# A change to a kernel

A Trainium2 kernel in raw Bass. Each change is traced through the code before it is run; then its result is given, and at the end why.

## The inputs

From the reference program:

~~~python
D_MODEL = 1024
BATCH = 1
SEQ = 512
DEPTH = 2
N_A = DEPTH // 2
N_B = DEPTH - N_A
H_A = 4
DK_A = D_MODEL // H_A
DV_A = 2 * DK_A
WIDTH_A = H_A * DV_A
CHUNK = 128
ROPE_BASE_A = 10000.0
H_B = 16
QK_NOPE = 128
QK_ROPE = 64
V_HEAD = 128
Q_LORA = 768
KV_LORA = 512
WIDTH_B = H_B * V_HEAD
Q_BLOCK = 128
ROPE_BASE_B = 10000.0
IN_A = H_A * DK_A * 2 + WIDTH_A + WIDTH_A
IN_B = Q_LORA + WIDTH_B
DEEPNORM_ALPHA = (2.0 * DEPTH) ** 0.25
DEEPNORM_BETA = (8.0 * DEPTH) ** -0.25
DEPTH_2 = 1
MIX_WIDTH = D_MODEL
POOL_WIDTH = MIX_WIDTH // 2
POOL_WINDOWS = (2, 4, 8, 16)
N_POOL_GROUPS = len(POOL_WINDOWS)
POOL_GROUP = POOL_WIDTH // N_POOL_GROUPS
NA_WIDTH = MIX_WIDTH - POOL_WIDTH
NA_HEAD_DIM = 64
NA_HEADS = NA_WIDTH // NA_HEAD_DIM
GRID_W = 64
WIN_ROWS = 8
WIN_COLS = 16
COL_BLOCK = 16
COL_BAND = 2 * WIN_COLS
N_COL_BLOCKS = GRID_W // COL_BLOCK
D_FF = 4 * D_MODEL
IN_WIDTH = POOL_WIDTH + 3 * NA_WIDTH
EPS = 1e-6
_drawn_inputs = setup_inputs
def setup_inputs(seed=0):
    out = dict(first_inputs(seed))
    for name, value in second_inputs(seed + 1).items():
        if name != "x":
            out[name + "_2"] = value
    return out
def setup_inputs(seed=0):
    import zlib
    import numpy as np
    out = dict(_drawn_inputs(seed))
    spreads = {}
    factors = {'b_q_norm': 8.0,
     'kv_norm': 8.0,
     'norm_mix_g_2': 4.723,
     'norm_mlp_g_2': 3.364,
     'final_g_2': 2.868}
    for name, (base, spread) in spreads.items():
        noise = np.random.default_rng([zlib.crc32(name.encode()), seed]).standard_normal(out[name].shape)
        drawn = base * np.exp(spread * noise) if base else spread * noise
        out[name] = __import__('jax').numpy.asarray(drawn.astype(out[name].dtype))
    for name, factor in factors.items():
        out[name] = (out[name] * factor).astype(out[name].dtype)
    return out
~~~

## The kernel

This version passes the check below. Parts that the changes do not touch are left out, as marked.

~~~python
from collections import namedtuple
from contextlib import ExitStack
import numpy as np
import concourse.bass as bass
from concourse import mybir
F32 = mybir.dt.float32
F32R = mybir.dt.float32r
BF16 = mybir.dt.bfloat16
ALU = mybir.AluOpType
ACT = mybir.ActivationFunctionType
AX = mybir.AxisListType.X
P = 128
SEQ = 512
DM = 1024
TT = SEQ // P
KX = DM // P
# ... lines 17 to 19 left out
MASKED = -1e30
HA, DKA, DVA = 4, 256, 512
VT = DVA // P
HB, NOPE, ROPE, VH = 16, 128, 64, 128
QLORA, KVLORA = 768, 512
KQ, KC = QLORA // P, KVLORA // P
PAIRS = HB // 2
SCALE_B = float(NOPE + ROPE) ** -0.5
# ... lines 28 to 39 left out
PAD = 8
# ... lines 41 to 44 left out
PAN = 2048
QK_REST = 320
# ... lines 47 to 51 left out
WO = L0 + 8
UP = WO + 4
END = UP + 16
# ... lines 55 to 59 left out
PK = 4
# ... lines 61 to 64 left out
AO = Seven(2, 0, 0, END, 0, (8, 8, 8, 8), ((0, 1), (2, 3), (4, 5), (6, 7), (0, 1), (2, 3), (6, 7)))
BO = Seven(2, 14, 14, END + 8, 8, (36, 36, 36, 36), ((2, 3), (4, 5), (6, 7), (0, 1), (2, 3), (4, 5), (6, 7)))
# ... lines 67 to 70 left out
HALF = SEQ // 2
# ... lines 72 to 74 left out
Q_ORDER = (3, 0, 2, 1)
TURNS = [(0, 3), (0, 0), (0, 2), (0, 1), (1, 3), (1, 2), (1, 1), (2, 3), (2, 2), (3, 3)]
# ... lines 77 to 88 stand in the diff
    order = ((0, 0), (0, 1), (1, 0), (1, 1)) if q == 0 else ((0, 0), (1, 0), (0, 1), (1, 1))
    return tuple((q, kk, c) for kk, c in order)
# ... lines 91 to 103 left out
def program(nc, t, out):
    with ExitStack() as ctx:
# ... lines 106 to 126 left out
        with ExitStack() as h:
            vs_a = sb("vs_a", [P, 2, 2, PK, HALF], F32R, h)
# ... lines 129 to 134 left out
        xhi = sb("xhi", [P, KX, SEQ], F32R)
        xlo = sb("xlo", [P, KX, SEQ], F32R)
        with ExitStack() as h:
            vs_b = sb("vs_b", [P, 2, 2, PK, HALF], F32R, h)
        xres = sb("xres", [P, TT, DM])
# ... lines 140 to 147 left out
        oT = sb("oT", [P, HA * VT, SEQ], F32, first_layer)
# ... lines 149 to 152 left out
            v_hi = sb("v_hi", [P, TT, DVA], F32R, h)
# ... lines 154 to 156 left out
            gate = sb("gate", [P, TT, DVA], F32, h)
            s_hi = sb("s_hi", [P, TRI], F32R, h)
            s_lo = sb("s_lo", [P, TRI], F32R, h)
            decay = sb("decay", [P, SEQ], F32, h)
            rope_a = sb("rope_a", [P, 2, SEQ], F32, h)
            work = sb("work", [P, 4, SEQ], F32, h)
            th = sb("th", [P, 2, DVA], F32, h)
# ... lines 164 to 257 left out
        landed = [sem(f"landed{i}") for i in range(2)]
# ... lines 259 to 262 left out
        f_hi = sem("f_hi")
        f_lo = sem("f_lo")
        half_done = sem("half_done")
        aux = {n: sem(f"ld_{n}") for n in ("x", "const", "decay", "kr", "rows", "rows2", "ropeb", "bias",
                                           "edge", "wp", "static", "grow")}
# ... lines 268 to 286 left out
        a_qk = sem("a_qk")
        a_q32 = sem("a_q32")
        a_qkhi = sem("a_qkhi")
        a_qklo = sem("a_qklo")
        a_vhi = sem("a_vhi")
        a_vlo = sem("a_vlo")
        a_s = sem("a_s")
        a_dec = sem("a_dec")
        a_shi = sem("a_shi")
        a_slo = sem("a_slo")
        a_th = sem("a_th")
        a_gt = sem("a_gt")
# ... lines 299 to 301 left out
        a_on = sem("a_on")
        a_m = sem("a_m")
        a_t = sem("a_t")
        a_ot = sem("a_ot")
# ... lines 306 to 327 left out
        b_kr = sem("b_kr")
# ... lines 329 to 335 stand in the diff
        m_q = sem("m_q")
# ... lines 337 to 386 left out
        t_sum = sem("t_sum")
        t_copy = first[3]
# ... lines 389 to 437 left out
        def seven_parts(st, d):
            if st is DN:
                hi, lo = up_set(d + 2)[1:]
            else:
                hi, lo = ((whi[0], wlo[0]), (whi[1], wlo[1]), (whi_a, wlo_a))[d % 3]
# ... lines 443 to 469 left out
        def sum_panel(st, i, g):
            return t["tsum"][st.sums + st.dq * i + g, :, :]
# ... lines 472 to 476 left out
        def parts(p):
            if p in APART:
                return whi_a, wlo_a
# ... lines 480 to 497 stand in the diff
            return pe.matmul(dst, a_lo, b_hi, start=False, stop=stop, skip_group_check=onto)
        block = ctx.enter_context(nc.Block())
        @block.sync
        def _(sp):
            def load(p, width=PAN, n=0):
                if p >= 2:
                    sp.wait_ge(w_lo, 2 * n + 2 * (p - 1))
                sp.dma_start(stage[p % 2][:, 0:width],
                             t["w"][bass.ds(n + p, 1), :, 0:width].rearrange("a p n -> (a p) n")
                             ).then_inc(landed[p % 2], 16)
            xt_view = xres[:, :, :].rearrange("p t (a n) -> p (t a) n", a=2)
            for c, r in enumerate(FIRST_W):
                sp.dma_start(stage[0][:, r], t["w"][0, :, r]).then_inc(first[c] if c < 4 else a_ld[0], 16)
                if c >= 3:
# ... lines 512 to 540 stand in the diff
                    sp.wait_ge(d_tlo, 2 * (st.at + d - 2))
# ... lines 542 to 551 stand in the diff
                seven_load(AO, d)
            for p in range(B0, M0 - 1):
                if p < B0 + 2:
                    sp.wait_ge(d_tlo, 2 * (AO.at + 13 + p - B0))
# ... lines 556 to 641 left out
        def _(pool):
            def split_lo(p, width=PAN, n=0):
                for s in range(2):
                    pool.wait_ge(w_hi, 2 * n + (MORE + 2 * p + s + 1))
                    r = slice(s * width // 2, (s + 1) * width // 2)
                    hi, lo = parts(p)
                    pool.tensor_tensor(lo[:, r], stage[p % 2][:, r], hi[:, r].bitcast(F32), ALU.subtract
                                       ).then_inc(w_lo, 1)
            def add_to_sum(st, i, g, src, copies, sums):
                pool.wait_ge(t_copy, 16 * (copies + 1))
                if sums:
                    pool.wait_ge(t_sum, 16 * sums)
                pool.dma_start(sum_panel(st, i, g), src, accum_op=ALU.add, max_dma_last_dim=8192).then_inc(t_sum, 16)
            def sum_step(st, i, copies, base):
                k, g = divmod(i, st.dq)
                if k == 0:
                    add_to_sum(st, 0, g, block_panel(st, 2, g), copies[0], 0)
                elif k == 1:
                    add_to_sum(st, 2, g, block_panel(st, 3, g), copies[0], 0)
                elif k == 2:
                    add_to_sum(st, 1, g, sum_panel(st, 0, g), copies[1], base + i)
                else:
                    add_to_sum(st, 3, g, sum_panel(st, 1, g), copies[1], base + i)
            def up_sum(k, g):
                pool.wait_ge(t_copy, 16 * ((12, 20)[k] + 1))
                pool.dma_start(t["usum"][k, g, :, :], t["w"][UP + g, :, 0:PAN], accum_op=ALU.add, max_dma_last_dim=8192
                               ).then_inc(t_sum, 16)
            def weights_lo(st, d):
                hi, lo = seven_parts(st, d)
                for b in range(2):
                    r = slice(b * PAN // 2, (b + 1) * PAN // 2)
                    pool.wait_ge(d_thi, 2 * (st.at + d) + b + 1)
                    pool.tensor_tensor(lo[:, r], seven_stage(st, d)[:, r], hi[:, r].bitcast(F32), ALU.subtract
                                       ).then_inc(d_tlo, 1)
            def operand_lo(st, d):
                hi, lo = operand_parts(st, d)
                pool.wait_ge(d_shi, st.op + d + 1)
                pool.tensor_tensor(lo, operand(st, d), hi.bitcast(F32), ALU.subtract).then_inc(d_slo, 1)
            def head_lo(h, j):
                hi, lo = a_parts(h, j)
# ... lines 682 to 709 stand in the diff
                split_lo(p)
# ... lines 711 to 771 left out
        def _(pe):
# ... lines 773 to 850 left out
            def seven(st, d, blocks, dst=None, c0=0, c1=512, start=False):
                s_hi, s_lo = operand_parts(st, d)
                wh, wl = [w.rearrange("p (k n) -> p k n", k=PK) for w in seven_parts(st, d)]
                f, g = divmod(d, st.dq)
                pe.wait_ge(d_slo, st.op + d + 1)
                for kk in range(PK):
                    if kk % 2 == 0:
                        pe.wait_ge(d_tlo, 2 * (st.at + d) + kk // 2 + 1)
                    for a in blocks:
                        r = slice(a * P, (a + 1) * P)
                        to = bank[st.banks[f][a]][:, c0:c1] if dst is None else dst
# ... lines 862 to 872 left out
            A, B, E, O = bank[0:4], bank[4:8], bank[0::2], bank[1::2]
# ... lines 874 to 876 left out
            def head_need(h, j, late):
                if j in BY_POOL:
                    pe.wait_ge(g_plo, 10 * h + 2 * BY_POOL[j] + 1 + late)
                else:
# ... lines 881 to 898 stand in the diff
                x_hi, x_lo = a_operand(j)
                for kk in range(PK):
                    if kk % 2 == 0:
                        head_need(h, j, kk > 0)
                    for a in range(2):
                        r = slice(a * P, (a + 1) * P)
                        last = split_dots(pe, banks[a][:, :], x_hi[:, kk, r], x_lo[:, kk, r], wh[:, kk, :], wl[:, kk, :],
                                          kk == 0 and not onto, kk == PK - 1, onto)
# ... lines 907 to 943 stand in the diff
                        last = split_dots(pe, B[q][:, :], s_hi[:, r], s_lo[:, r], v_hi[:, kt, :], v_lo[:, kt, :],
                                          kt == 0, kt == q)
# ... lines 946 to 955 stand in the diff
                inner(2, (2,))
                pe.wait_ge(a_vlo, 4 * h + 4)
                inner(3, (2, 3))
            def turn_head(h):
                pe.wait_ge(aux["const"], 48)
# ... lines 961 to 965 left out
            wh, wl = panel(A0, KX)
            for k in range(KX):
                c = (0, 1, 2, 2, 3, 3, 4, 4)[k]
                f = [slice(m * P, (m + 1) * P) for m in range(2)]
# ... lines 970 to 998 stand in the diff
            turn_x(xres, n_x, 0, 0)
            seven(AO, 13, (1,)).then_inc(d_pe, 1)
            turn_x(xres, n_x, 0, 1)
# ... lines 1002 to 1009 left out
            for q in range(TT):
                pe.wait_ge(b_clo, q + 1)
                r = slice(q * P, (q + 1) * P)
                for k in range(KX):
                    if q == 0 and k in (0, 3):
                        pe.wait_ge(w_lo, 2 * (M0 - 1) + 1 + (k > 0))
                    if q == 0 and k == KX - 1:
                        pe.wait_ge(b_wl, 8 * HA + 1)
                    wh, wl = ([w[:, k * QK_REST:(k + 1) * QK_REST] for w in parts(M0 - 1)] if k < KX - 1 else
# ... lines 1019 to 1334 left out
        def _(act):
# ... lines 1336 to 1342 left out
            def copy(dst, src, signal, scale=1.0):
                act.activation(dst, src, ACT.Copy, scale=scale).then_inc(signal, 1)
            def operand_hi(st, d):
                f, g = divmod(d, st.dq)
                if d >= 3:
                    act.wait_ge(d_pe, st.op + d - 2)
                if SUM_OF[f] is not None:
                    act.wait_ge(d_sum, st.sums + (2 * UPN + 8 if st is DN else 0) + st.dq * SUM_OF[f] + g + 1)
                copy(operand_parts(st, d)[0], operand(st, d), d_shi)
# ... lines 1352 to 1381 left out
            def copy_b11():
                for g in range(4):
                    act.dma_start(t["usum"][0, g, :, :], t["w"][UP + 4 + g, :, 0:PAN]).then_inc(t_copy, 16)
            def copy_b22():
                for j in range(8):
                    act.dma_start(t["usum"][1, j // 2, :, 1024 * (j % 2):1024 * (j % 2) + 1024].rearrange(
                        "p (a n) -> p a n", a=2),
                        t["w"][UP + 8 + j, :, 0:PAN].rearrange("p (a n) -> p a n", a=2)[:, :, 0:512]).then_inc(t_copy, 16)
# ... lines 1390 to 1472 left out
            for c, r in enumerate(FIRST_W):
                act.wait_ge(first[c] if c < 4 else a_ld[0], 16)
# ... lines 1475 to 1478 left out
            act.wait_ge(f_hi, 5)
            act.sem_inc(g_hi, 2)
            A, B, E, O = bank[0:4], bank[4:8], bank[0::2], bank[1::2]
            X = bank[0:2]
            def head_hi(h, j, ready, count):
                act.wait_ge(*ready)
# ... lines 1485 to 1508 stand in the diff
                    act.wait_ge(a_q32, 4 * h + (m + 1))
# ... lines 1510 to 1565 stand in the diff
                    act.wait_ge(a_on, 4 * h + q + 1)
                    copy(onorm[:, q, :], onorm[:, q, :], a_sc, small[:, 2, q:q + 1])
            def turned_out(h):
                for j in range(VT):
                    act.wait_ge(a_t, 4 * h + j + 1)
                    copy(oT[:, 4 * h + j, :], B[j][:, :], a_ot)
            for h in range(HA):
# ... lines 1573 to 1579 stand in the diff
                if d == 3:
                    turned_out(HA - 1)
                rounded(AO, d)
            act.activation(eps[:, 2:3], eps[:, 0:1], ACT.Sqrt)
            norms(0, ln=0, scratch=gate[:, :, :].rearrange("p (t a) n -> p t (a n)", a=2), round_=1, next_panel=B0,
                  free=d_pe, free1=d_pe, done=AO.at + 13)
            act.wait_ge(n_x, TT)
            act.dma_start(wkr[:, :], t["wkr"]).then_inc(aux["kr"], 16)
# ... lines 1588 to 1594 stand in the diff
                act.activation(c_tok[:, q, :], E[q][:, :], ACT.Square, accum_out=small[:, 3, q:q + 1]
# ... lines 1596 to 1662 left out
                    def tanh(m):
                        act.wait_ge(m_g, c(2, m + 3))
                        act.wait_ge(m_st[m], 32 * it + (16 * s + 16))
                        act.activation(gt[:, m, :], bank[0][:, :], ACT.Tanh, scale=0.5).then_inc(m_th, 1)
# ... lines 1667 to 1924 left out
        def _(dve):
            own = Own(dve, dv)
            def lo_of(dst, src, hi, signal):
                dve.tensor_tensor(dst, src, hi.bitcast(F32), ALU.subtract).then_inc(signal, 1)
# ... lines 1929 to 2189 left out
            A, B, E, O = bank[0:4], bank[4:8], bank[0::2], bank[1::2]
            dve.wait_ge(aux["const"], 48)
# ... lines 2192 to 2198 stand in the diff
                own.mark(dve.tensor_tensor(work[:, 0, :], b0, cos, ALU.mult))
                own.mark(dve.tensor_tensor(work[:, 1, :], b1, sin, ALU.mult))
# ... lines 2201 to 2203 left out
                dve.tensor_tensor(work[:, 0, :], work[:, 0, :], work[:, 1, :], ALU.subtract).then_inc(a_q32, 1)
                dve.tensor_tensor(work[:, 2, :], work[:, 2, :], work[:, 3, :], ALU.add).then_inc(a_q32, 1)
            def rope_lo(h, a):
                for m in range(2):
                    dve.wait_ge(a_qkhi, 4 * h + (2 * a + m + 1))
                    lo_of(qk_lo[:, 2 * a + m, :], work[:, 2 * m, :], qk_hi[:, 2 * a + m, :], a_qklo)
            def head_lo(h, j, b):
# ... lines 2211 to 2217 stand in the diff
                if i == 0:
                    ins = dve.tensor_tensor(x[0], a21, a22, ALU.add)
# ... lines 2220 to 2225 left out
                ins.then_inc(vs_s, 1)
            def operand_sum_lo(i):
                to = (vs_a, vs_a, vs_b, vs_b)[i][:, i % 2]
                src = gate[:, 0:2, :] if i == 2 else gate[:, 2:4, :]
                dve.wait_ge(vs_h, i + 1)
                lo_of(to[:, 1], src.rearrange("p t (a n) -> p (t a) n", a=2), to[:, 0], vs_l)
            def decays(h, i):
# ... lines 2233 to 2248 stand in the diff
                    operand_sum(0)
                    operand_sum(1)
# ... lines 2251 to 2321 stand in the diff
                    dve.wait_ge(a_o, 4 * h + (q + 1))
                    own.mark(dve.bn_stats(stat[:, q, 0, :], B[q][:, :]))
# ... lines 2324 to 2328 left out
                dve.tensor_scalar(small[:, 0, 0:TT], mv[:, :, 1], LN_EPS, 4.0, ALU.add, ALU.mult).then_inc(a_var, 1)
                dve.wait_ge(a_sd, h + 1)
                dve.reciprocal(small[:, 2, 0:TT], small[:, 1, 0:TT])
                dve.wait_ge(a_gt, 4 * h + 4)
                for q in range(TT):
                    dve.scalar_tensor_tensor(out=onorm[:, q, :], in0=B[q][:, :], scalar=mv[:, q, 0:1],
                                             in1=gate[:, q, :], op0=ALU.subtract, op1=ALU.mult).then_inc(a_on, 1)
            for h in range(HA):
# ... lines 2337 to 2346 stand in the diff
            gathers(AO, 0, 13)
            gathers(AO, 0, 14)
            dve.wait_ge(aux["rows"], 16)
# ... lines 2350 to 2357 left out
            dve.wait_ge(aux["ropeb"], 16 * HA + 16)
            def rotate(src, signal):
# ... lines 2360 to 2365 left out
                dve.tensor_tensor(rtmp[:, 0, :], rtmp[:, 0, :], rtmp[:, 1, :], ALU.add).then_inc(signal, 1)
# ... lines 2367 to 2369 left out
            for q in range(TT):
# ... lines 2371 to 2374 left out
                dve.tensor_scalar(small[:, 0, 4 + q:5 + q], small[:, 0, 4 + q:5 + q], 1.0 / QLORA, RMS_EPS, ALU.mult,
                                  ALU.add).then_inc(b_qms, 1)
# ... lines 2377 to 2381 left out
                dve.tensor_scalar(q_tok[:, q, 512:768], E[q][:, 0:256], small[:, 2, 4 + q:5 + q], None, ALU.mult
                                  ).then_inc(b_qtl, 1)
# ... lines 2384 to 2390 stand in the diff
            dve.wait_ge(b_krhi, 2 * HA + 1)
# ... lines 2392 to 2396 left out
            def pairs(it, last=False):
                for s in range(2):
# ... lines 2399 to 2417 left out
                    def softmax(e):
                        for i, q in enumerate(Q_ORDER):
# ... lines 2420 to 2422 left out
                            dve.tensor_tensor_reduce(bank[4 + q][:, 0:w], bank[4 + q][:, 0:w], mask[:, SEQ - w:],
                                                     scale=-SCALE_B, scalar=-MASKED, op0=ALU.add, op1=ALU.min,
# ... lines 2425 to 2437 left out
                    def gates(m):
                        dve.wait_ge(m_th, c(2, m + 1))
                        dve.scalar_tensor_tensor(out=gt[:, m, :], in0=gt[:, m, :], scalar=1.0, in1=bank[0][:, :],
                                                 op0=ALU.add, op1=ALU.mult).then_inc(m_gt, 1)
# ... lines 2442 to 2706 left out
    both = np.concatenate([b22, b21], 2).reshape(8, 2, P, 1024).transpose(0, 2, 1, 3).reshape(8, P, PAN)
# ... lines 2708 to 2711 left out
    at = 0
# ... lines 2713 to 2772 left out
~~~

## The check

Each version is built for the chip and then run in the instruction-level simulator with its race detector on. The run must end, and the outputs must be finite and agree with the reference within bounds. A version can fail by a data race, a semaphore race, a deadlock, NaN or inf, wrong values, a read of memory that it has not written, or a refusal by the build. The simulator fills memory that was never written with NaN and refuses most reads of bytes that still belong to an earlier tile.

## Change 1, to the kernel above

~~~diff
--- before.py
+++ after.py
@@ -77,12 +77,14 @@
 TRI = 1280
 LAST = ((0, 0), (1, 0), (0, 1), (2, 0), (2, 1), (3, 0), (3, 1))
 SPLITS = 9
-A_PANEL = (0, 1, 2, None, None, None, 5, 3, None)
-BY_POOL = {0: 0, 1: 1, 2: 2, 6: 3, 7: 4}
-BY_DVE = {3: 0, 4: 1, 5: 2, 8: 3}
+AQ, A_B11, AK, A_B21, A_B22, A_T1, A_T2, A_T3, A_T4 = range(9)
+A_B12 = 9
+A_PANEL = {AQ: 0, AK: 1, A_B11: 2, A_B21: 3, A_B12: 4, A_B22: 5}
+BY_POOL = {AQ: 0, A_B11: 1, AK: 2, A_B21: 3, A_B22: 4}
+BY_DVE = {A_T1: 0, A_T2: 1, A_T3: 2, A_T4: 3}
 S_ORDER = (3, 2, 1, 0)
 MORE = 2 * (SPLITS * HA - B0)
-LANDED = (16 * 2 * HA, 16 * 3 * HA)
+LANDED = (16 * 2 * HA, 16 * 2 * HA)
 def products(q, j):
     if (q, j) == (0, 1):
         return ((0, 0, 0), (0, 0, 1), (1, 0, 0), (0, 1, 0), (0, 1, 1), (1, 1, 0), (1, 0, 1), (1, 1, 1))
@@ -329,7 +331,7 @@
         b_kr32 = sem("b_kr32")
         b_krhi = sem("b_krhi")
         b_krlo = sem("b_krlo")
-        a_ld = (*landed, aux["ropeb"])
+        a_ld = (*landed, aux["ropeb"], aux["kr"])
         g_hi, g_plo, g_dlo, g_sum = w_hi, w_lo, b_wl, f_lo
         a_sc, a_c, a_k1 = zeros, b_kr, b_krhi
         vs_s, vs_h, vs_l = b_w, b_cms, b_crs
@@ -480,18 +482,22 @@
             i = (p + sum(p > b for b in APART)) % 2
             return whi[i], wlo[i]
         a_stage = (stage[0][:, 0:PAN], stage[1][:, 0:PAN], oT[:, 12:16, :].rearrange("p a n -> p (a n)"))
-        A_STAGE = (0, 1, 2, 2, 2, 1, 0, 1, 2)
+        A_STAGE = {AQ: 0, A_B22: 0, AK: 1, A_B12: 1, A_T3: 1, A_B11: 2, A_T1: 2, A_T2: 2, A_T4: 2, A_B21: 3}
         kept1 = grow[:, :].rearrange("p (a n) -> p a n", a=2)
         xt_k = xres[:, :, :].rearrange("p t (a n) -> p (t a) n", a=2)
+        def a_staged(h, j):
+            if j == A_B21:
+                return (oT[:, 8:12, :] if h == 0 else gate[:, :, :]).rearrange("p a n -> p (a n)")
+            return a_stage[A_STAGE[j]]
         def a_parts(h, j):
             i = (SPLITS * h + j) % 2
             return whi[i][:, 0:PAN], wlo[i][:, 0:PAN]
         def a_operand(j):
             h, t = slice(0, HALF), slice(HALF, SEQ)
-            return {2: (xhi[:, 0:4, h], xlo[:, 0:4, h]), 3: (vs_a[:, 0, 0], vs_a[:, 0, 1]),
-                    4: (vs_a[:, 1, 0], vs_a[:, 1, 1]), 5: (vs_b[:, 0, 0], vs_b[:, 0, 1]),
-                    6: (vs_b[:, 1, 0], vs_b[:, 1, 1]), 7: (xhi[:, 4:8, h], xlo[:, 4:8, h]),
-                    8: (xhi[:, 4:8, t], xlo[:, 4:8, t])}[j]
+            return {A_B11: (xhi[:, 0:4, h], xlo[:, 0:4, h]), A_T1: (vs_a[:, 0, 0], vs_a[:, 0, 1]),
+                    A_T2: (vs_a[:, 1, 0], vs_a[:, 1, 1]), A_T3: (vs_b[:, 0, 0], vs_b[:, 0, 1]),
+                    A_B22: (vs_b[:, 1, 0], vs_b[:, 1, 1]), A_B21: (xhi[:, 4:8, h], xlo[:, 4:8, h]),
+                    A_T4: (xhi[:, 4:8, t], xlo[:, 4:8, t])}[j]
         def split_dots(pe, dst, a_hi, a_lo, b_hi, b_lo, start, stop, onto=False):
             pe.matmul(dst, a_hi, b_hi, start=start, stop=False, skip_group_check=onto)
             pe.matmul(dst, a_hi, b_lo, start=False, stop=False, skip_group_check=onto)
@@ -512,29 +518,30 @@
                     x = FIRST_X[c]
                     sp.dma_start(xt_view[:, x, :], t["xT"][:, x, :]).then_inc(xt_ld[c], 16)
             def head_load(h, j):
-                p = 6 * h + (4 if j == 3 else A_PANEL[j])
-                i = 1 if j == 3 else A_STAGE[j]
-                sp.dma_start(a_stage[i], t["w"][p, :, 0:PAN]).then_inc(a_ld[i], 16)
+                sp.dma_start(a_staged(h, j), t["w"][6 * h + A_PANEL[j], :, 0:PAN]).then_inc(a_ld[A_STAGE[j]], 16)
             for h in range(HA):
-                if h:
-                    sp.wait_ge(g_plo, 10 * h - 2)
-                    head_load(h, 0)
-                    sp.wait_ge(g_plo, 10 * h)
-                    sp.wait_ge(g_sum, 3 + 4 * h)
-                head_load(h, 1)
-                if h:
-                    sp.wait_ge(g_dlo, 8 * h)
-                head_load(h, 2)
                 if h == 0:
+                    head_load(h, A_B11)
                     sp.dma_start(rope_a[:, :, :], t["rope_a"]).then_inc(aux["const"], 16)
                     sp.dma_start(ident[:, :], t["ident"]).then_inc(aux["const"], 16)
+                    head_load(h, AK)
                     sp.dma_start(cols[:, :], t["cols"]).then_inc(aux["const"], 16)
+                    head_load(h, A_B21)
+                else:
+                    sp.wait_ge(g_plo, 10 * h)
+                    sp.wait_ge(g_sum, 3 + 4 * h - 1)
+                    head_load(h, AQ)
+                    sp.wait_ge(g_dlo, 8 * h - 2)
+                    head_load(h, AK)
+                    sp.wait_ge(g_dlo, 8 * h)
+                    head_load(h, A_B11)
                 sp.wait_ge(g_plo, 10 * h + 2)
-                head_load(h, 6)
-                sp.wait_ge(g_plo, 10 * h + 4)
-                head_load(h, 3)
-                sp.wait_ge(g_dlo, 8 * h + 6)
-                head_load(h, 7)
+                head_load(h, A_B22)
+                if h:
+                    sp.wait_ge(a_on, 4 * h)
+                    head_load(h, A_B21)
+                sp.wait_ge(g_plo, 10 * h + 6)
+                head_load(h, A_B12)
             def seven_load(st, d):
                 f, g = divmod(d, st.dq)
                 if d >= 3:
@@ -542,10 +549,10 @@
                 if g == 0 and SUMMED[f] is not None:
                     sp.wait_ge(t_sum, 16 * st.ready[SUMMED[f]])
                 sp.dma_start(seven_stage(st, d)[:, 0:PAN], seven_panel(st, f, g)).then_inc(d_ld[(st.at + d) % 3], 16)
-            sp.wait_ge(g_plo, 10 * HA - 2)
+            sp.wait_ge(g_plo, 10 * HA)
+            sp.wait_ge(g_sum, 3 + 4 * HA - 1)
             seven_load(AO, 0)
-            sp.wait_ge(g_plo, 10 * HA)
-            sp.wait_ge(g_sum, 3 + 4 * HA)
+            sp.wait_ge(g_dlo, 8 * HA - 2)
             seven_load(AO, 1)
             sp.wait_ge(a_m, 7 * HA)
             for d in range(2, 14):
@@ -682,28 +689,35 @@
                 for b in range(2):
                     r = slice(b * PAN // 2, (b + 1) * PAN // 2)
                     pool.wait_ge(g_hi, 2 * (SPLITS * h + j) + b + 1)
-                    pool.tensor_tensor(lo[:, r], a_stage[A_STAGE[j]][:, r], hi[:, r].bitcast(F32), ALU.subtract
+                    pool.tensor_tensor(lo[:, r], a_staged(h, j)[:, r], hi[:, r].bitcast(F32), ALU.subtract
                                        ).then_inc(g_plo, 1)
             for c, r in enumerate(FIRST_W):
                 pool.wait_ge(f_hi, c + 1)
                 pool.tensor_tensor(wlo[0][:, r], stage[0][:, r], whi[0][:, r].bitcast(F32), ALU.subtract
                                    ).then_inc(g_plo if c >= 3 else f_lo, 1)
-            at = 0
             for h in range(HA):
                 for j in BY_POOL:
-                    if (h, j) == (0, 0):
+                    if (h, j) == (0, AQ):
                         continue
                     head_lo(h, j)
-                    at += 1
-                    if 6 <= at < 10 or 11 <= at < 15:
-                        sum_step(AO, at - 6 if at < 10 else at - 7, (4, 8), 0)
-                    elif 16 <= at < 20:
-                        up_sum(0, at - 16)
+                    if (h, j) == (1, A_B22):
+                        for i in range(4):
+                            sum_step(AO, i, (4, 8), 0)
+                    elif (h, j) == (2, A_B22):
+                        for i in range(2):
+                            add_to_sum(AO, 1, i, sum_panel(AO, 0, i), 8, 4)
+                    elif (h, j) == (3, A_B11):
+                        for i in range(2):
+                            add_to_sum(AO, 3, i, sum_panel(AO, 1, i), 8, 6)
+                    elif (h, j) == (3, A_B22):
+                        pool.wait_ge(t_sum, 16 * 8)
+                        for g in range(4):
+                            up_sum(0, g)
             pool.wait_ge(g_plo, 10 * HA)
             pool.sem_inc(w_lo, 2 * B0 - 10 * HA)
-            weights_lo(AO, 0)
             operand_lo(AO, 0)
             operand_lo(AO, 1)
+            weights_lo(AO, 0)
             weights_lo(AO, 1)
             pool.wait_ge(w_lo, 2 * (B0 + 1))
             for p in range(B0 + 1, M0 - 1):
@@ -881,18 +895,15 @@
                     pe.wait_ge(g_dlo, 8 * h + 2 * BY_DVE[j] + 1 + late)
             def turned_product(h, j):
                 wh, wl = [w.rearrange("p (k n) -> p k n", k=KX) for w in a_parts(h, j)]
-                if h:
-                    if j == 0:
-                        pe.wait_ge(a_vlo, 4 * h - 2)
-                    else:
-                        pe.wait_ge(a_c, 10 * h)
+                if h and j == AK:
+                    pe.wait_ge(a_ot, 4 * h - 2)
                 for m in range(2):
                     c = slice(m * P, (m + 1) * P)
                     for k in range(KX):
                         if m == 0 and k in (0, KX // 2):
                             head_need(h, j, k > 0)
-                        last = split_dots(pe, A[2 * j + m][:, :], wh[:, k, c], wl[:, k, c], xhi[:, k, :], xlo[:, k, :],
-                                          k == 0, k == KX - 1)
+                        last = split_dots(pe, (W if j == AQ else Y)[m][:, :], wh[:, k, c], wl[:, k, c], xhi[:, k, :],
+                                          xlo[:, k, :], k == 0, k == KX - 1)
                     last.then_inc(a_qk, 1)
             def block_product(h, j, banks, onto=False):
                 wh, wl = [w.rearrange("p (k n) -> p k n", k=PK) for w in a_parts(h, j)]
@@ -907,37 +918,33 @@
                 last.then_inc(a_m, 1)
             X, W, Y, Z = bank[0:2], bank[2:4], bank[4:6], bank[6:8]
             def head(h):
-                pe.wait_ge(a_q32, 4 * h + 2)
-                block_product(h, 2, X)
-                if h == 0:
-                    pe.wait_ge(vs_l, 1)
-                else:
+                if h:
+                    pe.wait_ge(a_c, 12 * h)
+                block_product(h, A_B11, X)
+                turned_product(h, AK)
+                pe.wait_ge(a_k1, 2 * h + 2)
+                block_product(h, A_B21, X, True)
+                pe.wait_ge(a_qklo, 4 * h + 4)
+                if h:
                     pe.wait_ge(a_ot, 4 * h)
-                block_product(h, 3, Z)
-                pe.wait_ge(a_qklo, 4 * h + 4)
                 for kt in S_ORDER:
                     for d in range(2):
                         r = slice(kt * P, (kt + 1) * P)
-                        to = (W + Y)[kt][:, 0:SEQ - kt * P]
+                        to = (W + Z)[kt][:, 0:SEQ - kt * P]
                         last = split_dots(pe, to, qk_hi[:, 2 + d, r], qk_lo[:, 2 + d, r],
                                           qk_hi[:, d, kt * P:], qk_lo[:, d, kt * P:], d == 0, d == 1)
                     last.then_inc(a_s, 1)
-                pe.wait_ge(a_dec, 4 * h + 2)
-                if h == 0:
-                    pe.wait_ge(vs_l, 2)
-                block_product(h, 4, Y)
-                pe.wait_ge(a_dec, 4 * h + 4)
-                if h == 0:
-                    pe.wait_ge(vs_l, 3)
-                block_product(h, 5, W)
-                pe.wait_ge(a_c, 10 * h + 4)
+                pe.wait_ge(a_vlo, 4 * h + 2)
                 if h == 0:
                     pe.wait_ge(vs_l, 4)
-                block_product(h, 6, Z)
-                pe.wait_ge(a_k1, 2 * h + 2)
-                block_product(h, 7, X, True)
-                pe.wait_ge(a_c, 10 * h + 6)
-                block_product(h, 8, W, True)
+                block_product(h, A_B22, X)
+                block_product(h, A_T1, Y)
+                pe.wait_ge(a_dec, 4 * h + 2)
+                block_product(h, A_T2, Z)
+                pe.wait_ge(a_dec, 4 * h + 4)
+                block_product(h, A_T3, W)
+                pe.wait_ge(a_c, 12 * h + 6)
+                block_product(h, A_T4, X)
                 def inner(q, kts):
                     for kt in kts:
                         r = slice(KT_AT[kt] + (q - kt) * P, KT_AT[kt] + (q - kt + 1) * P)
@@ -946,10 +953,8 @@
                     if kt == q:
                         last.then_inc(a_o, 1)
                 pe.wait_ge(a_slo, 4 * h + 4)
-                pe.wait_ge(a_vlo, 4 * h + 2)
                 inner(0, (0,))
                 inner(1, (0, 1))
-                pe.wait_ge(a_c, 10 * h + 8)
                 inner(2, (0, 1))
                 inner(3, (0, 1))
                 pe.wait_ge(a_vlo, 4 * h + 3)
@@ -970,29 +975,30 @@
                 pe.wait_ge(f_hi, c + 1)
                 pe.wait_ge(xt_hi, k + 1)
                 for m in range(2):
-                    pe.matmul(A[m][:, :], wh[:, k, f[m]], xhi[:, k, :], start=k == 0, stop=False)
+                    pe.matmul(W[m][:, :], wh[:, k, f[m]], xhi[:, k, :], start=k == 0, stop=False)
                 pe.wait_ge(g_plo if c >= 3 else f_lo, c - 2 if c >= 3 else c + 1)
                 for m in range(2):
-                    pe.matmul(A[m][:, :], wl[:, k, f[m]], xhi[:, k, :], start=False, stop=False)
+                    pe.matmul(W[m][:, :], wl[:, k, f[m]], xhi[:, k, :], start=False, stop=False)
                 pe.wait_ge(xt_lo, k + 1)
                 for m in range(2):
-                    last = pe.matmul(A[m][:, :], wh[:, k, f[m]], xlo[:, k, :], start=False, stop=k == KX - 1)
+                    last = pe.matmul(W[m][:, :], wh[:, k, f[m]], xlo[:, k, :], start=False, stop=k == KX - 1)
                     if k == KX - 1:
                         last.then_inc(a_qk, 1)
-            turned_product(0, 1)
             for h in range(HA):
                 head(h)
                 if h + 1 < HA:
-                    turned_product(h + 1, 0)
+                    pe.wait_ge(a_c, 12 * h + 10)
+                    turned_product(h + 1, AQ)
                     turn_head(h)
-                    turned_product(h + 1, 1)
             for d in range(13):
                 f, g = divmod(d, AO.dq)
                 if d == 2:
                     turn_head(HA - 1)
-                if g == 0 and f < 4:
-                    pe.wait_ge(a_vlo if f < 2 else a_ot, 4 * HA - 2 + 2 * (f % 2))
-                elif g == 0:
+                if d == 0:
+                    pe.wait_ge(a_c, 12 * HA)
+                elif g == 0 and f in (2, 3):
+                    pe.wait_ge(a_ot, 4 * HA - 2 + 2 * (f % 2))
+                elif g == 0 and f > 3:
                     seven_free(0, f, 8)
                 seven(AO, d, (0, 1)).then_inc(d_pe, 1)
             seven(AO, 13, (0,)).then_inc(d_end, 1)
@@ -1485,24 +1491,18 @@
                 act.wait_ge(*count)
                 for b in range(2):
                     r = slice(b * PAN // 2, (b + 1) * PAN // 2)
-                    copy(a_parts(h, j)[0][:, r], a_stage[A_STAGE[j]][:, r], g_hi)
+                    copy(a_parts(h, j)[0][:, r], a_staged(h, j)[:, r], g_hi)
             def operand_sum_hi(i, after):
                 act.wait_ge(vs_s, i + 1)
                 act.wait_ge(*after)
                 src = gate[:, 0:2, :] if i == 2 else gate[:, 2:4, :]
                 copy((vs_a, vs_a, vs_b, vs_b)[i][:, i % 2, 0], src.rearrange("p t (a n) -> p (t a) n", a=2), vs_h)
-            head_hi(0, 1, (a_ld[1], 16), (f_hi, 5))
+            head_hi(0, A_B11, (a_ld[2], 16), (f_hi, 5))
             def head(h):
                 act.wait_ge(a_dec, 4 * h)
                 act.dma_start(decay[:, :], t["decay"][bass.ds(h, 1), :, :].rearrange("a p n -> (a p) n")
                               ).then_inc(aux["decay"], 16)
-                if h == 2:
-                    act.wait_ge(t_copy, 16 * 9)
-                    copy_b11()
-                elif h == 3:
-                    act.wait_ge(t_copy, 16 * 13)
-                    copy_b22()
-                head_hi(h, 2, (a_ld[2], 16 * h + 16), (a_qk, 4 * h + 2))
+                head_hi(h, AK, (a_ld[1], 32 * h + 16), (a_qk, 4 * h + 2))
                 if h:
                     turned_out(h - 1)
                 for m in range(2):
@@ -1510,56 +1510,63 @@
                     copy(qk_hi[:, m, :], work[:, m % 2 * 2, :], a_qkhi)
                 if h == 0:
                     operand_sum_hi(0, (vs_s, 1))
-                head_hi(h, 3, (g_sum, 3 + 4 * h + 1), (a_qk, 4 * h + 4))
+                for a in range(2):
+                    act.wait_ge(a_m, 7 * h + 1)
+                    copy(kept1[:, a, :], X[a][:, :], a_k1)
+                head_hi(h, A_B21, (a_ld[3], 16 * h + 16), (a_m, 7 * h + 1))
                 if h == 0:
                     operand_sum_hi(1, (vs_s, 3))
                     operand_sum_hi(2, (vs_s, 3))
-                for a in range(2):
-                    act.wait_ge(a_m, 7 * h + 1)
-                    copy(kept1[:, a, :], X[a][:, :], a_k1)
+                    operand_sum_hi(3, (vs_s, 4))
+                head_hi(h, A_B22, (a_ld[0], 32 * h + 32), (a_qk, 4 * h + 4))
                 for m in range(2, 4):
                     act.wait_ge(a_q32, 4 * h + (m + 1))
                     copy(qk_hi[:, m, :], work[:, m % 2 * 2, :], a_qkhi)
-                if h == 0:
-                    operand_sum_hi(3, (vs_s, 4))
-                head_hi(h, 4, (g_sum, 3 + 4 * h + 3), (a_m, 7 * h + 1))
-                head_hi(h, 5, (g_sum, 3 + 4 * h + 2), (a_m, 7 * h + 2))
+                for q in range(2):
+                    act.wait_ge(a_m, 7 * h + 2)
+                    copy(v_hi[:, q, :], X[q][:, :], a_vhi)
+                head_hi(h, A_T1, (g_sum, 3 + 4 * h + 1), (a_m, 7 * h + 2))
                 for i, kt in enumerate(S_ORDER):
                     act.wait_ge(a_dec, 4 * h + i + 1)
                     copy(s_hi[:, KT_AT[kt]:KT_AT[kt] + SEQ - kt * P], work[:, kt, 0:SEQ - kt * P], a_shi)
-                head_hi(h, 6, (a_ld[0], 32 * h + 32), (a_m, 7 * h + 3))
-                head_hi(h, 7, (a_ld[1], 48 * h + 48), (a_m, 7 * h + 4))
-                def tanh(q, i):
-                    act.wait_ge(a_c, 10 * h + (7, 8, 5, 6)[q])
-                    if i >= 2:
-                        act.wait_ge(a_gt, 4 * h + i - 1)
-                    act.activation(th[:, i % 2, :], gate[:, q, :], ACT.Tanh, scale=0.5).then_inc(a_th, 1)
-                tanh(2, 0)
-                tanh(3, 1)
-                head_hi(h, 8, (g_sum, 3 + 4 * h + 4), (a_m, 7 * h + 5))
-                tanh(0, 2)
-                tanh(1, 3)
+                head_hi(h, A_T2, (g_sum, 3 + 4 * h + 3), (a_m, 7 * h + 3))
                 if h == 1:
                     act.wait_ge(t_copy, 16 * 5)
                     copy_blocks(AO, 1, 3)
-                for q in range(2):
+                elif h == 2:
+                    act.wait_ge(t_copy, 16 * 9)
+                    copy_b11()
+                elif h == 3:
+                    act.wait_ge(t_copy, 16 * 13)
+                    copy_b22()
+                    act.wait_ge(a_ot, 4 * h)
+                    operand_hi(AO, 0)
+                    operand_hi(AO, 1)
+                head_hi(h, A_T3, (g_sum, 3 + 4 * h + 2), (a_m, 7 * h + 4))
+                head_hi(h, A_T4, (g_sum, 3 + 4 * h + 4), (a_m, 7 * h + 5))
+                def tanh(q):
+                    act.wait_ge(a_c, 12 * h + (5, 6, 9, 10)[q])
+                    if q >= 2:
+                        act.wait_ge(a_gt, 4 * h + q - 1)
+                    act.activation(th[:, q % 2, :], gate[:, q, :], ACT.Tanh, scale=0.5).then_inc(a_th, 1)
+                tanh(0)
+                tanh(1)
+                if h + 1 < HA:
+                    head_hi(h + 1, AQ, (a_ld[0], 32 * h + 48), (a_m, 7 * h + 6))
+                else:
                     act.wait_ge(a_m, 7 * h + 6)
-                    copy(v_hi[:, q, :], X[q][:, :], a_vhi)
-                if h + 1 < HA:
-                    head_hi(h + 1, 0, (a_ld[0], 32 * h + 48), (a_m, 7 * h + 6))
-                else:
                     weights_hi(AO, 0)
+                    act.dma_start(xres[:, :, :], t["x"]).then_inc(aux["x"], 16)
+                tanh(2)
+                tanh(3)
                 for q in range(2, TT):
-                    act.wait_ge(a_c, 10 * h + 7 + q)
+                    act.wait_ge(a_c, 12 * h + 9 + q)
                     copy(v_hi[:, q, :], kept1[:, q - 2, :], a_vhi)
                 if h + 1 < HA:
-                    head_hi(h + 1, 1, (a_ld[1], 48 * h + 64), (a_m, 7 * h + 7))
+                    head_hi(h + 1, A_B11, (a_ld[2], 16 * h + 32), (a_m, 7 * h + 7))
                 else:
                     act.wait_ge(a_m, 7 * HA)
                     weights_hi(AO, 1)
-                    act.wait_ge(a_ot, 4 * h)
-                    operand_hi(AO, 0)
-                    operand_hi(AO, 1)
                 act.wait_ge(a_var, h + 1)
                 act.activation(small[:, 1, 0:TT], small[:, 0, 0:TT], ACT.Sqrt).then_inc(a_sd, 1)
                 for q in range(TT):
@@ -1573,7 +1580,6 @@
                 head(h)
                 if h == 0:
                     copy_blocks(AO, 0, 2)
-            act.dma_start(xres[:, :, :], t["x"]).then_inc(aux["x"], 16)
             act.wait_ge(a_o, 4 * HA)
             act.dma_start(rows[:, :, :], t["ln"][0]).then_inc(aux["rows"], 16)
             for d in range(2, 14):
@@ -1588,7 +1594,7 @@
             act.dma_start(mask[:, :], t["mask"]).then_inc(aux["kr"], 16)
             act.dma_start(rope_b[:, :, :], t["rope_b"]).then_inc(aux["ropeb"], 16)
             split_hi(B0 + 2, d_pe, AO.at + 14)
-            act.wait_ge(aux["kr"], 32)
+            act.wait_ge(aux["kr"], 16 * HA + 32)
             copy(wkr_hi[:, :], wkr[:, :], b_w)
             for q in range(TT):
                 act.wait_ge(b_c, q + 1)
@@ -2192,7 +2198,7 @@
             cos, sin = rope_a[:, 0, :], rope_a[:, 1, :]
             X, W, Y, Z = bank[0:2], bank[2:4], bank[4:6], bank[6:8]
             def rope(h, a):
-                b0, b1 = A[2 * a][:, :], A[2 * a + 1][:, :]
+                b0, b1 = [b[:, :] for b in (W, Y)[a]]
                 dve.wait_ge(a_qk, 4 * h + (2 * a + 2))
                 if a:
                     dve.wait_ge(a_qklo, 4 * h + 2)
@@ -2211,7 +2217,7 @@
                 hi, lo = a_parts(h, j)
                 r = slice(b * PAN // 2, (b + 1) * PAN // 2)
                 dve.wait_ge(g_hi, 2 * (SPLITS * h + j) + b + 1)
-                lo_of(lo[:, r], a_stage[A_STAGE[j]][:, r], hi[:, r], g_dlo)
+                lo_of(lo[:, r], a_staged(h, j)[:, r], hi[:, r], g_dlo)
             def operand_sum(i):
                 x = [gate[:, 2 * k:2 * k + 2, :].rearrange("p t (a n) -> p (t a) n", a=2) for k in (1, 0)]
                 a11, a12, a21, a22 = (xt_k[:, k:k + 4, r] for r in (slice(0, HALF), slice(HALF, SEQ)) for k in (0, 4))
@@ -2233,16 +2239,26 @@
                 kt = S_ORDER[i]
                 w = SEQ - kt * P
                 dve.wait_ge(a_s, 4 * h + i + 1)
-                dve.tensor_tensor(work[:, kt, 0:w], (W + Y)[kt][:, 0:w], decay[:, 0:w], ALU.mult).then_inc(a_dec, 1)
+                dve.tensor_tensor(work[:, kt, 0:w], (W + Z)[kt][:, 0:w], decay[:, 0:w], ALU.mult).then_inc(a_dec, 1)
             def head(h):
                 s0, s1, s2 = a_stage[2], a_stage[1], a_stage[0]
-                def gates(q, i):
-                    dve.wait_ge(a_th, 4 * h + i + 1)
-                    dve.scalar_tensor_tensor(out=gate[:, q, :], in0=th[:, i % 2, :], scalar=1.0, in1=gate[:, q, :],
+                def gates(q):
+                    dve.wait_ge(a_th, 4 * h + q + 1)
+                    dve.scalar_tensor_tensor(out=gate[:, q, :], in0=th[:, q % 2, :], scalar=1.0, in1=gate[:, q, :],
                                              op0=ALU.add, op1=ALU.mult).then_inc(a_gt, 1)
                 def v_low(q, src):
                     dve.wait_ge(a_vhi, 4 * h + q + 1)
                     lo_of(v_lo[:, q, :], src, v_hi[:, q, :], a_vlo)
+                def t1():
+                    dve.wait_ge(a_ld[1], 32 * h + 32)
+                    dve.wait_ge(g_plo, 10 * h + 4)
+                    dve.tensor_tensor(s0, s1, s0, ALU.subtract).then_inc(g_sum, 1)
+                def t3():
+                    dve.wait_ge(a_ld[0], 32 * h + 32)
+                    dve.tensor_tensor(s1, s2, s1, ALU.subtract).then_inc(g_sum, 1)
+                def both(j):
+                    for b in range(2):
+                        head_lo(h, j, b)
                 rope(h, 0)
                 rope_lo(h, 0)
                 if h == 0:
@@ -2251,71 +2267,66 @@
                     operand_sum_lo(0)
                     dve.wait_ge(vs_s, 1)
                     operand_sum(2)
-                dve.wait_ge(a_ld[1], 48 * h + 32)
-                dve.wait_ge(g_plo, 10 * h + 6)
-                dve.tensor_tensor(s0, s1, s0, ALU.subtract).then_inc(g_sum, 1)
-                dve.wait_ge(a_ld[0], 32 * h + 32)
-                dve.tensor_tensor(s1, s2, s1, ALU.subtract).then_inc(g_sum, 1)
-                dve.wait_ge(g_sum, 3 + 4 * h + 1)
-                for b in range(2):
-                    head_lo(h, 3, b)
-                if h == 0:
                     operand_sum_lo(1)
                     dve.wait_ge(vs_s, 3)
                     operand_sum(3)
+                    operand_sum_lo(2)
+                t1()
+                if h:
+                    t3()
                 rope(h, 1)
                 rope_lo(h, 1)
                 if h == 0:
-                    operand_sum_lo(2)
-                dve.tensor_tensor(s0, s2, s0, ALU.subtract).then_inc(g_sum, 1)
+                    operand_sum_lo(3)
+                for q in range(2):
+                    v_low(q, X[q][:, :])
+                if h == 0:
+                    t3()
                 dve.wait_ge(aux["decay"], 16 * h + 16)
                 dve.wait_ge(a_qklo, 4 * h + 4)
-                decays(h, 0)
-                decays(h, 1)
-                dve.wait_ge(g_sum, 3 + 4 * h + 3)
-                head_lo(h, 4, 0)
-                decays(h, 2)
-                head_lo(h, 4, 1)
-                decays(h, 3)
-                for b in range(2):
-                    head_lo(h, 5, b)
-                if h == 0:
-                    operand_sum_lo(3)
+                for i in range(TT):
+                    decays(h, i)
+                both(A_T1)
+                dve.wait_ge(g_dlo, 8 * h + 2)
+                dve.tensor_tensor(s0, s2, s0, ALU.subtract).then_inc(g_sum, 1)
                 for i, kt in enumerate(S_ORDER):
                     w = SEQ - kt * P
                     dve.wait_ge(a_shi, 4 * h + i + 1)
                     lo_of(s_lo[:, KT_AT[kt]:KT_AT[kt] + w], work[:, kt, 0:w], s_hi[:, KT_AT[kt]:KT_AT[kt] + w], a_slo)
+                dve.wait_ge(g_sum, 3 + 4 * h + 3)
+                both(A_T2)
+                dve.wait_ge(a_ld[3], 16 * h + 16)
+                dve.wait_ge(g_dlo, 8 * h + 4)
+                dve.tensor_tensor(s0, a_staged(h, A_B21), s0, ALU.subtract).then_inc(g_sum, 1)
+                both(A_T3)
                 dve.wait_ge(a_k1, 2 * h + 2)
-                dve.wait_ge(a_m, 7 * h + 3)
-                for a in range(2):
-                    dve.tensor_tensor(kept1[:, a, :], kept1[:, a, :], Y[a][:, :], ALU.add).then_inc(a_c, 1)
-                for a in range(2):
-                    dve.wait_ge(a_c, 10 * h + a + 1)
-                    dve.tensor_tensor(gate[:, a, :], kept1[:, a, :], Z[a][:, :], ALU.add).then_inc(a_c, 1)
-                dve.wait_ge(a_ld[1], 48 * h + 48)
-                dve.tensor_tensor(s0, s1, s0, ALU.subtract).then_inc(g_sum, 1)
-                dve.wait_ge(a_m, 7 * h + 4)
-                for a in range(2):
-                    dve.wait_ge(a_c, 10 * h + a + 3)
-                    dve.tensor_tensor(gate[:, 2 + a, :], gate[:, a, :], W[a][:, :], ALU.add).then_inc(a_c, 1)
-                gates(2, 0)
-                gates(3, 1)
                 dve.wait_ge(a_m, 7 * h + 5)
                 for a in range(2):
-                    dve.tensor_tensor(gate[:, a, :], gate[:, a, :], Z[a][:, :], ALU.add).then_inc(a_c, 1)
+                    dve.tensor_tensor(kept1[:, a, :], kept1[:, a, :], Z[a][:, :], ALU.add).then_inc(a_c, 1)
+                for a in range(2):
+                    dve.wait_ge(a_c, 12 * h + a + 1)
+                    dve.tensor_tensor(gate[:, 2 + a, :], kept1[:, a, :], Y[a][:, :], ALU.add).then_inc(a_c, 1)
+                for a in range(2):
+                    dve.wait_ge(a_c, 12 * h + a + 3)
+                    dve.tensor_tensor(gate[:, a, :], gate[:, 2 + a, :], X[a][:, :], ALU.add).then_inc(a_c, 1)
                 dve.wait_ge(g_sum, 3 + 4 * h + 4)
-                for b in range(2):
-                    head_lo(h, 8, b)
-                gates(0, 2)
-                gates(1, 3)
-                for q in range(2):
-                    v_low(q, X[q][:, :])
+                both(A_T4)
+                dve.wait_ge(a_m, 7 * h + 6)
+                for a in range(2):
+                    dve.tensor_tensor(kept1[:, a, :], kept1[:, a, :], W[a][:, :], ALU.add).then_inc(a_c, 1)
+                for a in range(2):
+                    dve.tensor_tensor(gate[:, 2 + a, :], gate[:, 2 + a, :], W[a][:, :], ALU.add).then_inc(a_c, 1)
+                gates(0)
+                gates(1)
                 dve.wait_ge(a_m, 7 * h + 7)
                 for a in range(2):
-                    dve.tensor_tensor(kept1[:, a, :], kept1[:, a, :], W[a][:, :], ALU.add).then_inc(a_c, 1)
+                    dve.wait_ge(a_c, 12 * h + a + 7)
+                    dve.tensor_tensor(kept1[:, a, :], kept1[:, a, :], X[a][:, :], ALU.add).then_inc(a_c, 1)
                 for q in range(2, TT):
-                    dve.wait_ge(a_c, 10 * h + 7 + q)
+                    dve.wait_ge(a_c, 12 * h + 9 + q)
                     v_low(q, kept1[:, q - 2, :])
+                gates(2)
+                gates(3)
                 if h == HA - 1:
                     combine(AO, 2)
                 for q in range(TT):
@@ -2337,10 +2348,10 @@
                 head(h)
             dve.wait_ge(d_slo, AO.at + 2)
             dve.wait_ge(d_tlo, 2 * (AO.at + 2))
-            dve.wait_ge(aux["x"], 16)
             for d in range(2, 13):
                 if d == 4:
                     dve.wait_ge(a_ot, 4 * HA)
+                    dve.wait_ge(aux["x"], 16)
                 gathers(AO, 0, d)
                 remainders(AO, d)
             remainders(AO, 13)
@@ -2384,7 +2395,7 @@
             for j in range(KQ):
                 dve.wait_ge(b_qhi, j + 1)
                 lo_scaled(ql_lo[:, j, :], bank[j][:, :], cols[:, COL_QG + j:COL_QG + j + 1], ql_hi[:, j, :], b_qlo)
-            dve.wait_ge(b_kr, 10 * HA + 1)
+            dve.wait_ge(b_kr, 12 * HA + 1)
             rotate(bank[7][:, :], b_kr32)
             dve.wait_ge(b_kr32, 1)
             dve.tensor_copy(kr_hi[:, :], rtmp[:, 0, :]).then_inc(b_krhi, 1)
~~~

### Trace

1. Inventory, in diff order.
- Names AQ..A_T4 = 0..8, A_B12 = 9; A_PANEL becomes a dict, BY_POOL and BY_DVE are keyed by name; LANDED[1] 192 → 128.
- a_ld gains aux["kr"]; B21 gets stage 3 (oT[8:12] at h=0, gate later); a_operand is keyed by name.
- Sync: load order and waits; AO loads 0 and 1.
- Pool: order AQ, B11, AK, B21, B22; DRAM sums moved; operand_lo before weights_lo(AO,0).
- PE: Q in W (banks 2,3), K in Y (4,5), S in W+Z, T1→Y, T2→Z, T3→W, B22 and T4→X; a_c 12 per head.
- ACT: split order, operand_hi and the x DMA earlier; kr wait 96.
- DVE: t1, t3, reordered sums, aux["x"] wait at d=4, b_kr wait 49.

2. Is the algebra kept? On DVE `s0, s1, s2 = a_stage[2], a_stage[1], a_stage[0]`. t1 gives B12−B11, t3 gives B22−B12, the third sum gives B22−T1, the fourth B21−T2. kept1 = P1+Z, gate[2+a] = kept1+Y, gate[a] = gate[2+a]+X (B22 product), then W goes into kept1 and gate[2+a], and X (T4) into kept1. These are C12, C22 and C21; X after `block_product(h, A_B21, X, True)` is C11. Panels match the old ones: B11 2, B21 3, B12 4, B22 5. Operands keep their pairings.

3. Load counts. Stage 0 has AQ and B22 per head: 32h+16, 32h+32. Stage 1 has AK and B12: 32h+16, 32h+32. Four heads give 128 each, equal to LANDED. Stage 2 has B11, 16h+16; stage 3 has B21, 16h+16. Each load waits on consumers of the previous load on that semaphore, so no two are in flight together. Final kr total is 64+32 = 96, the new wait.

4. Stage reuse. B22(0) over AQ: g_plo 2. B12 over AK: g_plo 10h+6, AK's second half. AQ(1) over B22: g_plo 10 and g_sum 6, the third sum, the last reader of stage 0. AK(1) over T3: g_dlo 6. B11(1) over T4: g_dlo 8. t1 overwrites B11 only after g_plo 10h+4. The third sum overwrites T1 after g_dlo 8h+2, the fourth T2 after g_dlo 8h+4. For AO, load 0 has g_plo 40 and g_sum 18; load 1 has g_dlo 30, T3 of head 3.

5. B21 in gate: can its load hit live gate data? `sp.wait_ge(a_on, 4 * h)` is past the last gate reader of head h−1. Can DVE then write gate while Pool still reads B21? DVE waits a_m 7h+5; PE reached that after B21's product, which needed g_plo 10h+8. At h=0 the bytes are oT[8:12], first written by turned_out(2) in head 3.

6. Split slots, (9h+j)%2. B21 waits a_m 7h+1 (B11), B22 a_qk 4h+4 (AK), T1 a_m 7h+2, T2 7h+3, T3 7h+4, T4 7h+5, next AQ 7h+6, next B11 7h+7: in each case the user two places earlier. Head 3: slot 0 last holds T3 ((27+7)%2), and weights_hi(AO,0) waits a_m 27; slot 1 waits 28. ACT issues splits in index order, so g_hi counts 2(9h+j)+b+1 hold.

7. PSUM. B11→X(h) waits a_c 12h, past the last read of T4's X. K→Y(h) waits a_ot 4h−2: turned_out(h−1) has emptied banks 4 and 5. S→W+Z waits a_qklo 4h+4 (Q read) and a_ot 4h. B22→X waits a_vlo 4h+2, after both v_hi and v_lo reads. T2→Z after a_dec 4h+2: kt 3 and 2 are Z[1], Z[0]. T3→W after a_dec 4h+4. T4→X and the outputs in Y, Z follow a_c 12h+6. Next Q→W follows a_c 12h+10. seven d=0 waits 48; banks 4..7 wait a_ot 14 and 16. The first two-pass read of X into kept1 is closed by a_k1 2h+2 before the B21 accumulation.

8. Is kept1 overwritten before head h−1's v_low read? ACT's copy waits a_m 7h+1; PE issued B11(h) after inner(3), which waited a_vlo 4h. Ordered.

9. Head 0 operand sums: DVE lo(0), sum(2), lo(1), sum(3), lo(2); ACT hi(1), hi(2) at vs_s 3, hi(3) at vs_s 4. sum(3) follows lo(1), which waited vs_h 2, so no ring. The body of operand_sum is partly left out. B22 needs vs_l 4, which lo(3) supplies before v_low.

10. Ring search in a middle head, h=1. DVE t1 waits B12, which waits AK's Pool split, which waits ACT after a_qk 6: available from PE. Sync first waits a_on 4, already given by DVE in head 0. v_low(0) waits a_vhi 5: ACT has qk_hi m=2,3 from rope(1) before it. both(T1) follows decays; S waits only a_qklo 8 and a_ot 4. PE T4 waits a_c 18, produced before both(T4). gates(0) waits tanh(0), a_c 17. ACT's v_hi(2) follows tanh(3), whose a_gt 6 comes from gates(1), issued before v_low(2). tanh indices (5,6,9,10) match the writes of gate[0], [1], [2], [3]. No cycle.

11. DRAM sums. t_copy reaches 80, 144, 208, 336. Head 1: four adds without a sum wait. Head 2: both adds wait t_sum 64, all four earlier ones. The second repeats 64 with the first in flight; could that be met by the wrong increment? The first wait on the same queue already needed the full 64. Head 3: 96, then `pool.wait_ge(t_sum, 16 * 8)` before up_sum. Each accumulate's source and destination are complete, which the Trainium skill demands in its DMA page: nothing holds an accumulating DMA's bytes against another access except waiting for the semaphore.

12. operand_hi(AO,0..1) now runs in head 3 when ACT has seen only a_m 24. If its destination were xhi or vs_a it would race with T1..T4; operand_parts is left out. A destination in qk_hi/qk_lo would be free, since S precedes B22's product. The source guard a_ot 12 stays. Undecided, no failure shown.

13. The x DMA writes xres; printed readers of the old contents are head 0's sums, long done. DVE waits for it at d=4, so gathers(AO,0,2) and (3) must not touch xres; gathers is left out. b_kr 49 = 12·4+1 agrees. Whether another hidden wait uses aux["kr"] at its old value cannot be seen.

14. Forecast: every printed count, slot, bank and chain closes. The riskiest new printed access is B21 in gate, closed by a_on 4h before and a_m 7h+5 after. Residual risk lies in operand_parts and the later aux["x"] wait; a fault there would be a data race. A pass is expected.

Verdict before the run: it passes the check (chance of passing: 76 in 100).

### Result

The version passed the check.

## Why change 1 passed

A near version failed with a semaphore race:

~~~text
SemaphoreRace: SP (I-115) waits for semaphore $244 t_sum >= 128, which can be met by Pool (I-657) (incremented it to 128) and also by Pool (I-657) (incremented it to 128), Pool (I-671) (incremented it to 144), Pool (I-673) (incremented it to 160), Pool (I-677) (incremented it to 192): on hardware the wait may pass after either.
~~~

From that version to this one:

~~~diff
--- before.py
+++ after.py
@@ -711,4 +711,5 @@
                             add_to_sum(AO, 3, i, sum_panel(AO, 1, i), 8, 6)
                     elif (h, j) == (3, A_B22):
+                        pool.wait_ge(t_sum, 16 * 8)
                         for g in range(4):
                             up_sum(0, g)
~~~

The weakest place is `t_sum`, one semaphore shared by two kinds of Pool DMA. Before the change the eighth add came in head 2 and the `up_sum` calls in head 3, one after each of Pool's last four splits there. The change puts the last adds into head 3 too: after `(3, A_B11)` come the seventh and eighth `add_to_sum`. After `(3, A_B22)` come four `up_sum` calls, which themselves wait only for `t_copy` at 208. The sync queue loads a summed panel after `sp.wait_ge(t_sum, 16 * st.ready[SUMMED[f]])`. The message gives 128 for the wait concerned, which is 16 times the eight adds.

Without `pool.wait_ge(t_sum, 16 * 8)`, an `up_sum` may be in flight with an add. The message says the wait for 128 can be met by I-657 alone, or by I-657 together with I-671, I-673 and I-677, which carry the count to 144, 160 and 192. I-657 is likely the eighth add and the others likely `up_sum` DMAs.

The deciding rule stands in the message and in the Trainium skill's DMA page: increments arrive separately from up to 16 engines, so two DMAs in flight on one semaphore can fill a count before the earlier one has landed. With the line, 128 is complete before Pool issues any `up_sum`, so only the eight adds can meet the wait. What the near version does on a chip is not run.

The trace in hindsight. The forecast was right. Step 11 came closest. It quoted `pool.wait_ge(t_sum, 16 * 8)` and counted the 64, 96 and 128 waits correctly, but justified the 128 wait only by complete sources and destinations of the accumulates. It did not follow the sync queue's own wait on `t_sum`, which that line protects, and step 14 named B21 in `gate` as the riskiest access instead. Steps 9, 12 and 13 rested partly on left-out lines (`operand_sum`, `operand_parts`, `gathers`). The passing run settles their doubts for the simulator only.

To carry over. When DMAs that increment a shared semaphore are moved together, check every waiter on it, on other queues too: the next group must be ordered after the waiter's wait or after the increments which that wait counts, and `pool.wait_ge(t_sum, 16 * 8)` ensures the latter here.
